# A change to a kernel

A Trainium2 kernel in raw Bass. Each change is traced through the code before it is run; then its result is given, and at the end why.

## The inputs

From the reference program:

~~~python
D_MODEL = 1024
BATCH = 1
SEQ = 512
DEPTH = 2
GRID_W = 64
CTX_LEN = 256
HEAD_DIM = 64
A_HEADS = 8
A_KV_HEADS = 2
B_HEADS = 8
WIN_R = 8
WIN_C = 16
C_HEADS = 4
C_DK = 128
C_DV = 128
CONV_K = 5
CHUNK = 64
Q_BLOCK = 128
D_FF = 4 * D_MODEL
N_BRANCH = 3
ROPE_BASE = 10000.0
EPS = 1e-6
A_Q = A_HEADS * HEAD_DIM
A_KV = A_KV_HEADS * HEAD_DIM
B_W = B_HEADS * HEAD_DIM
C_K = C_HEADS * C_DK
C_V = C_HEADS * C_DV
BRANCH_W = A_Q
IN_SPLITS = (A_Q, A_KV, A_KV, B_W, B_W, B_W, 2 * C_K + C_V, C_V, 2 * C_HEADS, 2 * C_HEADS, N_BRANCH * D_MODEL)
IN_OFFSETS = [int(o) for o in np.cumsum(IN_SPLITS)[:-1]]
N_IN = sum(IN_SPLITS)
F32 = jnp.float32
kernel_name = 'hybrid_dit_gqa_natten_gdelta'
_drawn_inputs = setup_inputs
def setup_inputs(seed: int = 0) -> dict:
    key = jax.random.key(seed)
    ks = jax.random.split(key, 24)
    def nrm(k, shape, scale):
        return scale * jax.random.normal(k, shape, F32)
    def gain(k, shape):
        return 1.0 + 0.02 * jax.random.normal(k, shape, F32)
    dt = jnp.exp(jax.random.uniform(ks[10], (DEPTH, 2, C_HEADS), F32, math.log(1e-3), math.log(1e-1)))
    return {
        'x': nrm(ks[0], (BATCH, SEQ, D_MODEL), 1.0),
        'c': nrm(ks[1], (BATCH, D_MODEL), 1.0),
        'ctx': nrm(ks[2], (BATCH, CTX_LEN, D_MODEL), 1.0),
        'c_ctx': nrm(ks[3], (D_MODEL,), 1.0),
        'w_mod': nrm(ks[4], (DEPTH, D_MODEL, 6 * D_MODEL), 0.5 * D_MODEL ** -0.5),
        'b_mod': nrm(ks[5], (DEPTH, 6 * D_MODEL), 0.01),
        'norm_mix': gain(ks[6], (DEPTH, D_MODEL)),
        'w_in': nrm(ks[7], (DEPTH, D_MODEL, N_IN), D_MODEL ** -0.5),
        'q_norm_a': gain(ks[8], (DEPTH, HEAD_DIM)),
        'k_norm_a': gain(ks[9], (DEPTH, HEAD_DIM)),
        'rpb_b': nrm(ks[11], (DEPTH, B_HEADS, 2 * WIN_R - 1, 2 * WIN_C - 1), 0.1),
        'conv_c': nrm(ks[12], (DEPTH, CONV_K, 2 * C_K + C_V), CONV_K ** -0.5),
        'a_log_c': jnp.log(jax.random.uniform(ks[13], (DEPTH, 2, C_HEADS), F32, 1.0, 16.0)),
        'dt_bias_c': dt + jnp.log(-jnp.expm1(-dt)),
        'o_norm_c': gain(ks[14], (DEPTH, C_DV)),
        'w_branch': nrm(ks[15], (DEPTH, N_BRANCH, BRANCH_W, D_MODEL), BRANCH_W ** -0.5),
        'w_out': nrm(ks[16], (DEPTH, D_MODEL, D_MODEL), D_MODEL ** -0.5),
        'norm_ffn': gain(ks[17], (DEPTH, D_MODEL)),
        'w_ffn1': nrm(ks[18], (DEPTH, D_MODEL, D_FF), D_MODEL ** -0.5),
        'w_ffn2': nrm(ks[19], (DEPTH, D_FF, D_MODEL), D_FF ** -0.5),
        'norm_final': gain(ks[20], (D_MODEL,)),
    }
def setup_inputs(seed=0):
    import zlib
    import numpy as np
    out = dict(_drawn_inputs(seed))
    spreads = {}
    factors = {'b_mod': 2.698,
     'norm_mix': 8.0,
     'q_norm_a': 8.0,
     'k_norm_a': 8.0,
     'rpb_b': 23.861,
     'o_norm_c': 8.0,
     'norm_ffn': 4.414,
     'norm_final': 8.768}
    for name, (base, spread) in spreads.items():
        noise = np.random.default_rng([zlib.crc32(name.encode()), seed]).standard_normal(out[name].shape)
        drawn = base * np.exp(spread * noise) if base else spread * noise
        out[name] = jnp.asarray(drawn.astype(out[name].dtype))
    for name, factor in factors.items():
        out[name] = (out[name] * factor).astype(out[name].dtype)
    return out
~~~

## The kernel

This version passes the check below. Parts that the changes do not touch are left out, as marked.

~~~python
from contextlib import ExitStack
import numpy as np
import concourse.bass as bass
from concourse import mybir
F32 = mybir.dt.float32
F32R = mybir.dt.float32r
ALU = mybir.AluOpType
ACT = mybir.ActivationFunctionType
AX = mybir.AxisListType
P = 128
D = 1024
KC = D // P
LAT, CTX = 512, 256
TOK = LAT + CTX
TT, LT = TOK // P, LAT // P
DEPTH = 2
GRID_W, ROWS = 64, LAT // 64
HD = 64
A_H, A_KV, B_H, C_H = 8, 2, 8, 4
WIN_R, WIN_C = 8, 16
CONV = 5
FF = 4 * D
# ... lines 23 to 29 left out
GF = 4
HALF = P // 2
# ... lines 32 to 34 left out
C_ID, C_ONE, C_BLK, C_ROT, C_UI, C_LI, C_TRI, C_IDH, C_COS, C_SIN, C_MASK = (
# ... lines 36 to 41 left out
    same = (i[:, None] // 64) == (i[None, :] // 64)
# ... lines 43 to 50 left out
    row, col = (i % HALF)[:, None], np.arange(HALF)[None, :]
# ... lines 52 to 56 left out
    pair = (i % HD) // 2
# ... lines 58 to 64 left out
        c0 = np.clip(col - WIN_C // 2, 0, GRID_W - WIN_C)
# ... lines 66 to 73 left out
    def mark(self, *key, by=1):
        self.n += by
        self.book[(self.name,) + key] = self.n
        return self.sem, by
    def at(self, *key):
        if self.book["final"]:
            return self.sem, self.book[(self.name,) + key]
        return self.sem, 1
def program(nc, a, out, x_store, skew, bias_rows, z_store, book):
    book["final"] = book.get("final", False)
    with ExitStack() as ctx:
        def sb(name, shape):
            return ctx.enter_context(nc.sbuf_tensor(name, shape, F32))
# ... lines 87 to 91 left out
        modcs = sb("modcs", [P, 2, 48, 2])
        gains = sb("gains", [P, 2, 2, KC, 2])
        small = sb("small", [P, 64])
        eps = sb("eps", [P, 2])
# ... lines 96 to 109 left out
        hh, hl = (ctx.enter_context(nc.sbuf_tensor(n, [P, KC, TOK], F32R)) for n in ("hh", "hl"))
# ... lines 111 to 122 left out
        fh, fl = (nc.alloc_sbuf_tensor_at(n, [P, 2, GF, TOK], F32R, offset=r_at + 4 * o)
# ... lines 124 to 129 left out
        PS = [ctx.enter_context(nc.psum_tensor(f"ps{i}", [P, 1024], F32)) for i in range(4)]
# ... lines 131 to 138 left out
        ident, ones, blk, rot = (cst[:, c:c + P] for c in (C_ID, C_ONE, C_BLK, C_ROT))
# ... lines 140 to 142 left out
        rs_n, sq_n, ht = r(15360, TOK), r(N0, 2, TOK), r(N0 + 2 * TOK, 3, TOK)
        ftmp = r(4 * GF * TOK, 2, TOK)
        xT = r(XT0, KC, TOK)
# ... lines 146 to 164 left out
        baT = r(9216, TOK)
# ... lines 166 to 181 left out
        mh, ml = (nc.alloc_sbuf_tensor_at(n, [P, KC, TOK], F32R, offset=r_at + 4 * o) for n, o in (("mh", 0), ("ml", S0)))
# ... lines 183 to 186 left out
        tiles = ([4, 5, 0, 1, 2, 3], [5, 4, 3, 2, 1, 0])
        masks = {k: cst[:, C_TRI + HALF * n:C_TRI + HALF * n + HALF] for n, k in enumerate(("UI", "LI", "US", "LS"))}
        ident_half = cst[:, C_IDH:C_IDH + HALF]
        NG = FF // P // GF
# ... lines 191 to 196 left out
        m_cum, m_strict, m_aq = ("UI", "LI"), ("LS", "US"), ("UI", "LI")
        def want_out(l, t):
            return l == 0 or t < LT
        def square_home(k):
# ... lines 201 to 206 stand in the diff
            return v.unsqueeze(1).to_broadcast([P, C_H, HALF])
        def along(v, n=P):
            return v.unsqueeze(2).to_broadcast([v.shape[0], v.shape[1], n])
        def power(d, i):
# ... lines 211 to 223 left out
        act_done, dve_done, pool_done, pe_done = sig("act_done"), sig("dve_done"), sig("pool_done"), sig("pe_done")
# ... lines 225 to 228 left out
        def take(pe, *key):
            n = turn["n"]
            turn["n"] += 1
            book[("ps",) + key] = n
            if n >= 4:
                pe.wait_ge(ps_free[n % 4], 2 * (n // 4))
            return PS[n % 4]
        def full(*key):
            n = book.get(("ps",) + key, 0) if book["final"] else 0
            return ps_full[n % 4], n // 4 + 1
        def filled(*key):
            return ps_full[book[("ps",) + key] % 4], 1
        def pair(*key):
            return PS[book.get(("ps",) + key, 0) % 4]
        def runs(n):
            return ((0, CUT), (CUT, TOK)) if n == TOK else ((0, n),)
        def landing(n):
            return LAT - CUT if n == TOK else 0
        def landed(n, *key):
            return pair(*key)[:, landing(n):landing(n) + n]
        def spread_at(n):
            return LAT - n // 2
        def free(*key, by=2):
            return ps_free[book.get(("ps",) + key, 0) % 4], by
# ... lines 253 to 255 left out
        def read_first(*key):
# ... lines 257 to 269 left out
        def cols(w, l, c0, n=P, r0=0, rn=KC):
            return w[l, r0 * P:(r0 + rn) * P, c0:c0 + n].rearrange("(k p) n -> p k n", p=P)
        c_order = [4, 5, 6, 7, 8, 9, 10, 11, 0, 1, 2, 3]
# ... lines 273 to 315 left out
        for n, (l, name, i, kn, pieces, split_) in enumerate(slots):
# ... lines 317 to 341 left out
        def weights(pe, l, name, i=0):
            pe.wait_ge(*pool_done.at("wlo", l, name, i))
            s = where[l, name, i][2] % NSPL
            return slot_view(wh, s, l, name, i), slot_view(wl, s, l, name, i)
# ... lines 346 to 348 left out
        def _(pe):
# ... lines 350 to 363 left out
            def project_abreast(jobs, ntok, ready, rhs=None):
                rh, rl = rhs or (hh, hl)
                homes = [take(pe, *key)[:, landing(ntok):landing(ntok) + ntok] for key, _ in jobs]
                def products(i, k):
                    key, (ah, al) = jobs[i]
                    for t0, t1 in runs(ntok):
                        to = homes[i][:, t0:t1]
                        mm(to, ah[:, k, :], rh[:, k, t0:t1], start=(k == 0), stop=False)
                        mm(to, ah[:, k, :], rl[:, k, t0:t1], start=False, stop=False)
                        last = mm(to, al[:, k, :], rh[:, k, t0:t1], start=False, stop=(k == KC - 1))
                    return last
                for k in range(ABREAST):
                    pe.wait_ge(*ready(k))
                    for i in range(len(jobs)):
                        products(i, k)
                for i, (key, _) in enumerate(jobs):
                    for k in range(ABREAST, KC):
                        if i == 0:
                            pe.wait_ge(*ready(k))
                        last = products(i, k)
                    last.then_inc(*filled(*key))
# ... lines 385 to 421 left out
            def attention(l):
# ... lines 423 to 425 left out
                for p in range(len(work) + 2):
# ... lines 427 to 454 left out
                    if p >= 2:
# ... lines 456 to 468 left out
                        for b in range(nk):
                            for u in range(2):
                                c0 = HD * (u if br == "A" else 2 * hp + u)
# ... lines 472 to 479 left out
                    if 1 <= p <= len(work):
                        br, hp, t = work[p - 1]
                        nk = key_tiles(br, t)
                        for u in range(2):
                            pe.wait_ge(*act_done.at("exp", l, p - 1, u))
                            for b in range(nk):
                                to = PS[2][:, 512 * u + P * b:512 * u + P * b + P] if b < 4 else \
# ... lines 487 to 499 left out
            def delta_decays(l, s, d):
                pe.wait_ge(*pool_done.at("R", l, s, d))
                ps = take(pe, "bc", l, s, d)
                rows = [flat(rbuf[d])[lo:lo + HALF, :] for lo in (0, HALF)]
# ... lines 504 to 506 left out
            def key_products(ps, right, l, s):
                for d in range(2):
                    for h in range(C_H):
                        for lo in (0, HALF):
                            c0, o = tiles[d][s] * P + lo, 512 * d + h * HALF
# ... lines 512 to 533 left out
            def inverse_products(l, s, i):
                ps = take(pe, "X", l, s, i)
                for d in range(2):
# ... lines 537 to 542 left out
                    last.then_inc(*(filled("X", l, s, i) if d else pe_done.mark("X", l, s, i)))
# ... lines 544 to 549 left out
                    turned[0] = mod_steps[l][point]
                    modulation(*turned[0])
            def quarter_sums(ps, sq, n, start=True, stop=True):
                w = n // 4
# ... lines 554 to 561 stand in the diff
                    last = mm(ps[:, c0 + g * w:c0 + g * w + w], pick, rows[lo:lo + HALF, 0:w], start=True, stop=True)
                return last
            def norm(l, which, ntok):
                ps = take(pe, "ss", l, which)
                for k in (KC - 3, KC - 2, KC - 1):
                    pe.wait_ge(*(dve_done.at("sum", l, which, k) if k == KC - 3 else act_done.at("sq", l, which, k)))
                    last = quarter_sums(ps, sq_n[:, 0, :] if k == KC - 3 else square_home(k), ntok,
                                        start=(k == KC - 3), stop=(k == KC - 1))
                last.then_inc(*pe_done.mark("ss", l, which))
                pe.wait_ge(*dve_done.at("rs", l, which))
                spread(ps, rs_n, ntok).then_inc(*filled("ss", l, which))
            pe.wait_ge(*consts_in.at())
            for l in range(DEPTH):
# ... lines 575 to 581 left out
                if l == 0:
                    def params(ll):
                        pe.wait_ge(*params_in.at(ll))
                        ps = take(pe, "params", ll)
                        tr(ps[:, 0:P], prow[:, :], ident).then_inc(*filled("params", ll))
# ... lines 587 to 589 left out
                    for t in range(TT):
                        last = mm(ps[:, t * P:t * P + P], small[:, 16 + t:17 + t].to_broadcast([P, P]), ident,
                                  start=True, stop=True)
                    last.then_inc(*filled("ss", 0, "mix"))
                    pe.wait_ge(*act_done.at("ccol"))
                    modulation(0, 0)
                    for cb in range(4):
# ... lines 597 to 606 stand in the diff
                for p in range(2, 15):
                    if p < 12:
                        j = c_order[p]
                        project(("c", l, j), weights(pe, l, "c", j), conv_cols(l, j))
# ... lines 611 to 615 left out
                    if p == 2:
                        pe.wait_ge(*read("baT", l))
# ... lines 618 to 660 left out
                for s in range(TT):
                    more, out_wanted = s + 1 < TT, want_out(l, tiles[0][s])
                    xs, aqs, qds = xbuf[s % 2], aqbuf[s % 2], qdbuf[s % 3]
                    for d in range(2):
# ... lines 665 to 667 left out
                        for h in range(C_H):
                            for c, lo in enumerate((0, HALF)):
                                c0 = 512 * c + h * HALF
# ... lines 671 to 677 left out
                    for c in range(2):
                        n = 2 * s + c
                        S = state[:, n % 2, :, :]
                        rows = [slice(HALF * cc, HALF * cc + HALF) for cc in (c, 1 - c)]
                        chunk = (c, 1 - c)
# ... lines 683 to 690 left out
                        for d in range(2):
                            pe.wait_ge(*read("kcd", l, s, d))
                            pe.wait_ge(*(read_first("so", l, n - 1, d) if n else dve_done.at("S0", l)))
                        for h in range(C_H):
                            for d in range(2):
                                ins = mm(new[d][:, h * P:h * P + P], cdbuf[d][:, chunk[d], h, :], S[:, 4 * d + h, :],
                                         start=False, stop=(h == C_H - 1))
                        ins.then_inc(*filled("vn", l, n))
                        if more and c:
                            inverse_products(l, s + 1, 1)
                        if more:
# ... lines 702 to 707 stand in the diff
                        for h in range(C_H):
                            for d in range(2):
                                ins = mm(so[d][:, h * P:h * P + P], kbuf[d][rows[d], h, :], vnbuf[d][rows[d], h, :],
# ... lines 711 to 723 stand in the diff
                            for d in range(2):
                                pe.wait_ge(*pool_done.at("AQ", l, s, d))
                            for h in range(C_H):
                                for d in range(2):
                                    ins = mm(o[d][:, h * P:h * P + P], aqs[d][rows[d], h, :], vnbuf[d][rows[d], h, :],
                                             start=False, stop=(h == C_H - 1))
                                    if h == C_H - 1:
                                        ins.then_inc(*filled("so", l, n, d))
# ... lines 732 to 780 left out
                for x in range(24):
                    project(("gate", l, x), weights(pe, l, "gate", x), nt)
                    slot_read(l, "gate", x, "gate", l, x)
                    n = branches[x // 8]
                    project(("br", l, x), weights(pe, l, "br", x), nt, rhs=(ohi[n], olo[n]), kn=4,
                            ready=(lambda k: dve_done.at("olo", l, n, k)) if x % 8 == 0 else None)
                    slot_read(l, "br", x, "br", l, x)
# ... lines 788 to 806 stand in the diff
                            project(("ff1", l, i), weights(pe, l, "ff1", i), nt)
                            slot_read(l, "ff1", i, "ff1", l, i)
                    if g:
                        b = (g - 1) % 2
                        pe.wait_ge(*dve_done.at("flo", l, GF * g - 1))
# ... lines 812 to 820 stand in the diff
                    last = tr(ps[:, k * P:k * P + P], fin_T[:, k, t * P:t * P + P], ident)
                return last
            def token_sums(ps, sq, start, stop):
                for t in range(LT):
                    last = mm(ps[:, 4 * t:4 * t + 4], sq[:, t * P:t * P + P], ones[:, 0:4], start=start and t == 0,
                              stop=stop and t == LT - 1)
                return last
            pe.wait_ge(*dve_done.at("sum", DEPTH, "fin", KC - 2))
# ... lines 829 to 840 left out
        def attention_scalar(eng, l):
            work = att_pairs(l)
            def exps(p, u):
# ... lines 844 to 851 left out
                nc.scalar.activation(prob[br][p % 2][:, u, 0:n], score_ps(l, p)[u][:, 0:n], ACT.Exp,
                                     bias=stat[:, sl, 0:1], accum_out=stat[:, sl, 1:2])\
# ... lines 854 to 921 left out
        def _(act):
            A = nc.scalar.activation
            def square(l, which, ntok, k):
                act.wait_ge(*(read("out", l, k) if which == "ffn" else read("ff2", l - 1, NG - 1, k)))
# ... lines 926 to 931 stand in the diff
            def norm(l, which, ntok, first=0):
                if first == 0:
                    root_table()
                for k in range(first, KC):
                    square(l, which, ntok, k)
                if which == "ffn":
                    high(l, "ff1", 2, ahead=0)
                if l and which == "mix":
                    high(l, "ba", ahead=0)
                if l == 0 and which == "mix":
                    act.wait_ge(*full("ss", l, which))
                    A(rs_n[:, 0:ntok], pair("ss", l, which)[:, 0:ntok], ACT.Copy).then_inc(*free("ss", l, which))
                else:
                    act.wait_ge(*pe_done.at("ss", l, which))
                    A(rs_n[:, 0:ntok // 4], pair("ss", l, which)[:, 0:ntok // 4], ACT.Sqrt, scale=1.0 / D, bias=eps[:, 0:1])\
                        .then_inc(*act_done.mark("root", l, which))
                if l == 0 and which == "mix":
                    high(l, "ba", ahead=0)
                if which == "ffn" or l == 0:
                    act.wait_ge(*dve_done.at("gain", l, int(which == "ffn")))
                w = int(which == "ffn")
                for k in range(KC):
                    if k % 2 == 0:
                        act.wait_ge(*dve_done.at("scaled", l, which, k))
                        for t0, t1, c in spans(ntok):
                            A(hh[:, k, t0:t1], ht[:, k % 3, t0:t1], ACT.Identity, bias=modcs[:, l, 24 * w + k, c:c + 1])\
                                .then_inc(*act_done.mark("hhi", l, which, k))
                    else:
                        act.wait_ge(*dve_done.at("scaled", l, which, k))
                        for t0, t1, c in spans(ntok):
                            A(ht[:, k % 3, t0:t1], ht[:, k % 3, t0:t1], ACT.Identity, scale=gains[:, l, w, k, c:c + 1],
                              bias=modcs[:, l, 24 * w + k, c:c + 1]).then_inc(*act_done.mark("aff", l, which, k))
                        act.wait_ge(*act_done.at("aff", l, which, k))
                        A(hh[:, k, 0:ntok], ht[:, k % 3, 0:ntok], ACT.Copy).then_inc(*act_done.mark("hhi", l, which, k))
# ... lines 966 to 970 left out
            def high(l, name, i=0, ahead=2, cap=None):
                last = where[l, name, i][2] + ahead
                last = min(last, len(order) - 1 if cap is None else where[cap][2])
                while sent[0] <= last:
                    n, slot = sent[0], order[sent[0]]
                    w = raw_weights(act, *slot)
                    if slot[1:] == ("qa", 0):
                        act.wait_ge(*full("mod", *later_mods[slot[0]][-1]))
                    if n >= NSPL:
                        act.wait_ge(*full(*book.get(("last",) + order[n - NSPL], ("x", 0))))
                    A(slot_view(wh, n % NSPL, *slot), w, ACT.Copy).then_inc(*act_done.mark("whi", *slot))
                    sent[0] += 1
# ... lines 983 to 991 left out
            act.wait_ge(*dve_done.at("eps"))
            act.wait_ge(*act_done.at("xsq", TT - 1))
            A(small[:, 8:8 + TT], small[:, 0:TT], ACT.Sqrt, scale=1.0 / D, bias=eps[:, 0:1]).then_inc(*act_done.mark("root0"))
            act.wait_ge(*cond_in.at())
            act.wait_ge(*dve_done.at("ccol0"))
# ... lines 997 to 1005 stand in the diff
                        .then_inc(*free("ba", l, by=1))
                    act.wait_ge(*dve_done.at("absa", l))
                    A(gtmp[:, :, :], gtmp[:, :, :], ACT.Exp, scale=-1.0).then_inc(*act_done.mark("expa", l))
# ... lines 1009 to 1169 left out
                for j in range(5):
                    n = TOK if j >= 4 else nt
                    act.wait_ge(*full("ass", l, j))
                    A(arr[:, 0:n], pair("ass", l, j)[:, 0:n], ACT.Sqrt, scale=1.0 if j < 4 else 1.0 / HD,
                      bias=eps[:, 1:2] if j < 4 else eps[:, 0:1])\
# ... lines 1175 to 1208 left out
                for x in range(24):
                    high(l, "gate", x)
                    act.wait_ge(*full("gate", l, x))
                    if x >= 2:
                        act.wait_ge(*dve_done.at("merge", l, x - 2))
                    A(gsig[:, x % 2, 0:nt], landed(nt, "gate", l, x), ACT.Sigmoid).then_inc(*free("gate", l, x))
                    if 1 <= x < 9:
                        branch_high(l, (x - 1) // 4, (x - 1) % 4)
                    if x == 23:
                        high(l, "out", 1, ahead=0)
# ... lines 1219 to 1231 stand in the diff
                    if j >= 2:
                        act.wait_ge(*dve_done.at("flo", l, j - 2))
                    else:
                        act.wait_ge(*dve_done.at("h", l, "ffn", KC - 1))
                    f = ftmp[:, j % 2, 0:nt]
                    A(f, landed(nt, "ff1", l, j), ACT.Relu).then_inc(*free("ff1", l, j))
                    act.wait_ge(*dve_done.at("fsq", l, j))
                    A(fh[:, j // GF % 2, j % GF, 0:nt], f, ACT.Copy).then_inc(*act_done.mark("fhi", l, j))
                    if j % GF == GF - 1 and j >= GF:
                        for i in range(4):
# ... lines 1242 to 1255 stand in the diff
            act.wait_ge(*full("ssf"))
            A(small[:, 0:4 * LT], pair("ssf")[:, 0:4 * LT], ACT.Sqrt, scale=1.0 / D, bias=eps[:, 0:1])\
                .then_inc(*free("ssf"))
            act.wait_ge(*dve_done.at("rsf"))
# ... lines 1260 to 1264 left out
        def _(dve):
            V = nc.vector
            def square_sum(l, which, ntok, k):
                dve.wait_ge(*act_done.at("sq", l, which, k))
                dve.wait_ge(*(dve_done.at("sum", l, which, k - 1) if k > 1 else act_done.at("sq", l, which, 0)))
                V.tensor_tensor(sq_n[:, 0, 0:ntok], sq_n[:, 0, 0:ntok], square_home(k)[:, 0:ntok], ALU.add)\
                    .then_inc(*dve_done.mark("sum", l, which, k))
# ... lines 1272 to 1274 left out
            def norm(l, which, ntok):
# ... lines 1276 to 1281 left out
                rs = rs_n
                if (l, which) != (0, "mix"):
                    rs = pair("ss", l, which)[:, spread_at(ntok):spread_at(ntok) + ntok]
                w = int(which == "ffn")
                dve.wait_ge(*dve_done.at("gain", l, w))
                for k in range(KC + 1):
# ... lines 1288 to 1295 left out
                    elif k < KC:
                        for t0, t1, c in spans(ntok):
                            V.scalar_tensor_tensor(out=ht[:, k % 3, t0:t1], in0=xT[:, k, t0:t1],
                                                   scalar=gains[:, l, w, k, c:c + 1], in1=rs[:, t0:t1],
                                                   op0=ALU.mult, op1=ALU.mult).then_inc(*dve_done.mark("scaled", l, which, k))
                    if k:
                        m = k - 1
                        dve.wait_ge(*act_done.at("hhi", l, which, m))
                        if m % 2 == 0:
                            for t0, t1, c in spans(ntok):
                                V.scalar_tensor_tensor(out=hl[:, m, t0:t1], in0=ht[:, m % 3, t0:t1],
                                                       scalar=modcs[:, l, 24 * w + m, c:c + 1],
                                                       in1=hh[:, m, t0:t1].bitcast(F32), op0=ALU.add, op1=ALU.subtract)\
                                    .then_inc(*dve_done.mark("h", l, which, m))
# ... lines 1310 to 1315 stand in the diff
                    if p < len(work):
                        br, hp, t = work[p]
                        n = key_tiles(br, t) * P
                        dve.wait_ge(*pe_done.at("S", l, p))
                        for u in range(2):
                            ps, sl = score_ps(l, p)[u], 2 * (p % 4) + u
                            if br == "B" and t < LT:
                                h = 2 * hp + u
                                dve.wait_ge(*pool_done.at("E", l, h))
# ... lines 1325 to 1375 left out
            for l in range(DEPTH):
                nt = TOK if l == 0 else LAT
                pcol, modc = pcols[:, l, :], modcs[:, l, :, :]
                if l == 0:
                    def params(ll):
                        dve.wait_ge(*full("params", ll))
                        V.tensor_copy(pcols[:, ll, :], pair("params", ll)[:, 0:P]).then_inc(*free("params", ll))
# ... lines 1383 to 1388 left out
                    V.reciprocal(small[:, 16:16 + TT], small[:, 8:8 + TT]).then_inc(*dve_done.mark("rs0"))
                    params(0)
                    for cb in range(4):
# ... lines 1392 to 1398 stand in the diff
                    V.tensor_tensor(gt[:, :, :], pair("ba", l)[:, 0:96].rearrange("p (t n) -> p t n", t=TT)[:, :, 8:16],
                                    abc[:, 1, :].unsqueeze(1).to_broadcast([P, TT, 8]), ALU.add)\
                        .then_inc(*free("ba", l, by=1))
                    dve.wait_ge(*read("ba", l))
                    V.scalar_tensor_tensor(out=gtmp[:, :, :], in0=gt[:, :, :], scalar=-1.0, in1=gt[:, :, :],
                                           op0=ALU.mult, op1=ALU.max).then_inc(*dve_done.mark("absa", l))
                    dve.wait_ge(*act_done.at("expa", l))
                    V.tensor_scalar(gtmp[:, :, :], gtmp[:, :, :], 1.0, None, ALU.add).then_inc(*dve_done.mark("1+e", l))
# ... lines 1407 to 1578 left out
                to = TT if l == 0 else LT
# ... lines 1580 to 1630 left out
                for x in range(24):
# ... lines 1632 to 1641 left out
                    else:
                        V.memset(small[:, 63:64], 0.0).then_inc(*dve_done.mark("merge", l, x))
# ... lines 1644 to 1646 left out
                def residual(key, j, gate):
                    dve.wait_ge(*full(*key))
                    sp_ = spans(nt)
                    for t0, t1, c in sp_:
                        V.scalar_tensor_tensor(out=xT[:, j, t0:t1], in0=landed(nt, *key)[:, t0:t1],
# ... lines 1652 to 1665 stand in the diff
                            f = ftmp[:, j % 2, 0:nt]
                            dve.wait_ge(*read("ff1", l, j))
                            V.tensor_tensor(f, f, f, ALU.mult).then_inc(*dve_done.mark("fsq", l, j))
                            if j % GF:
                                low(l, j - 1)
                        low(l, GF * g + GF - 1)
                    if g:
# ... lines 1673 to 1684 stand in the diff
            for t in range(1, LT, 2):
                dve.wait_ge(*full("fin", t))
                V.tensor_scalar(r(16384 + 1024 * t, 1024), pair("fin", t)[:, :], small[:, 16 + 4 * t:17 + 4 * t], None,
                                ALU.mult).then_inc(*free("fin", t))
        @block.gpsimd
        def _(pool):
# ... lines 1691 to 1695 left out
            def params(l):
                if l:
                    pool.wait_ge(*full("params", l - 1))
                rows = lambda v: v.rearrange("(k p) -> k p", p=P)
# ... lines 1700 to 1800 left out
                        pool.wait_ge(*(pe_done.at("S", l, 2 * s - 1, d, 0) if want_out(l, tiles[0][s - 1])
                                       else full("so", l, 2 * s - 1, d)))
# ... lines 1803 to 1954 left out
~~~

## The check

Each version is built for the chip and then run in the instruction-level simulator with its race detector on. The run must end, and the outputs must be finite and agree with the reference within bounds. A version can fail by a data race, a semaphore race, a deadlock, NaN or inf, wrong values, a read of memory that it has not written, or a refusal by the build. The simulator fills memory that was never written with NaN and refuses most reads of bytes that still belong to an earlier tile.

## Change 1, to the kernel above

~~~diff
--- before.py
+++ after.py
@@ -201,6 +201,12 @@
             return sq_n[:, k // 6, :] if k in (0, 6) else ht[:, k % 3, :]
         def conv_cols(l, j):
             return TOK if l == 0 or j >= 4 else LAT
+        def in_parts(l, which):
+            return (l, which) in ((0, "ffn"), (1, "mix"))
+        def token_part(q):
+            return ((0, LAT), (LAT, TOK))[q]
+        def quarter_home(q):
+            return rs_n[:, LAT // 4 * q:LAT // 4 * q + (LAT, CTX)[q] // 4]
         def flat(v):
             return v.rearrange("p a b -> p (a b)")
         def over_heads(v):
@@ -554,8 +560,65 @@
                 for g in range(4):
                     last = mm(ps[32 * g:32 * g + 32, 0:w], ones[:, 0:32], sq[:, g * w:g * w + w], start=start, stop=stop)
                 return last
-            def spread(ps, rows, n):
-                w, c0 = n // 4, spread_at(n)
+            def part_sums(l, which, ps, q):
+                t0, t1 = token_part(q)
+                for k in (KC - 3, KC - 2, KC - 1):
+                    pe.wait_ge(*(dve_done.at("sum", l, which, k, q) if k == KC - 3 else act_done.at("sq", l, which, k, q)))
+                    last = quarter_sums(ps[:, t0:t1], (sq_n[:, 0, :] if k == KC - 3 else square_home(k))[:, t0:t1], t1 - t0,
+                                        start=(k == KC - 3), stop=(k == KC - 1))
+                last.then_inc(*pe_done.mark("ss", l, which, q))
+            def part_spread(l, which, ps, q):
+                t0, t1 = token_part(q)
+                pe.wait_ge(*dve_done.at("rs", l, which, q))
+                last = spread(ps[:, t0:t1], quarter_home(q), t1 - t0, 0)
+                last.then_inc(*(filled("ss", l, which) if q else pe_done.mark("spread", l, which)))
+            def tail_and_lead(tail, weights_of, rhs, l, which, lead, lead_weights, kn=KC, m0=lambda i: 0):
+                (rh, rl), homes = rhs, [take(pe, *key) for key in tail]
+                ps = take(pe, "ss", l, which)
+                for q in range(2):
+                    t0, t1 = token_part(q)
+                    for i, key in enumerate(tail):
+                        ah, al = (v[:, :, m0(i):m0(i) + P] for v in weights_of(i))
+                        to = homes[i][:, t0:t1]
+                        for k in range(kn):
+                            mm(to, ah[:, k, :], rh[:, k, t0:t1], start=(k == 0), stop=False)
+                            mm(to, ah[:, k, :], rl[:, k, t0:t1], start=False, stop=False)
+                            last = mm(to, al[:, k, :], rh[:, k, t0:t1], start=False, stop=(k == kn - 1))
+                        last.then_inc(*(filled(*key) if q else pe_done.mark("part", *key)))
+                        if q and i < 2:
+                            (part_sums, part_spread)[i](l, which, ps, 0)
+                homes, both = [], []
+                def products(i, k, q):
+                    t0, t1 = runs(TOK)[q]
+                    (ah, al), to = both[i], homes[i][:, t0:t1]
+                    mm(to, ah[:, k, :], hh[:, k, t0:t1], start=(k == 0), stop=False)
+                    mm(to, ah[:, k, :], hl[:, k, t0:t1], start=False, stop=False)
+                    return mm(to, al[:, k, :], hh[:, k, t0:t1], start=False, stop=(k == KC - 1))
+                def begin(i):
+                    both.append(lead_weights(i))
+                    homes.append(take(pe, *lead[i])[:, landing(TOK):landing(TOK) + TOK])
+                begin(0)
+                for k in range(KC):
+                    pe.wait_ge(*dve_done.at("h", l, which, k, 0))
+                    products(0, k, 0)
+                    if k == 0:
+                        begin(1)
+                    products(1, k, 0)
+                    if k == 1:
+                        part_sums(l, which, ps, 1)
+                    if k == 4:
+                        part_spread(l, which, ps, 1)
+                begin(2)
+                for k in range(KC):
+                    products(2, k, 0)
+                for i, key in enumerate(lead):
+                    for k in range(KC):
+                        if i == 0:
+                            pe.wait_ge(*dve_done.at("h", l, which, k))
+                        last = products(i, k, 1)
+                    last.then_inc(*filled(*key))
+            def spread(ps, rows, n, c0=None):
+                w, c0 = n // 4, spread_at(n) if c0 is None else c0
                 for g in (0, 2, 1, 3):
                     lo = HALF * (g // 2)
                     pick = ident[lo:lo + HALF, 32 * g:32 * g + 1].to_broadcast([HALF, P])
@@ -597,10 +660,10 @@
                         if cb < 3:
                             modulation(0, cb + 1)
                         modulation_columns(0, cb)
-                else:
-                    norm(l, "mix", TOK)
-                first = [(("c", l, c_order[p]), weights(pe, l, "c", c_order[p])) for p in range(2)]
-                project_abreast(first + [(("baT", l), weights(pe, l, "ba"))], TOK, lambda k: dve_done.at("h", l, "mix", k))
+                if l == 0:
+                    first = [(("c", l, c_order[p]), weights(pe, l, "c", c_order[p])) for p in range(2)]
+                    project_abreast(first + [(("baT", l), weights(pe, l, "ba"))], TOK,
+                                    lambda k: dve_done.at("h", l, "mix", k))
                 for p in range(2):
                     slot_read(l, "c", c_order[p], "c", l, c_order[p])
                 slot_read(l, "ba", 0, "baT", l)
@@ -702,6 +765,13 @@
                             power_products(l, s + 1, 2 * c)
                         so = [take(pe, "so", l, n, d) for d in range(2)]
                         o = [so[d][rows[d], 512:1024] for d in range(2)]
+                        if out_wanted:
+                            for d in range(2):
+                                pe.wait_ge(*pool_done.at("qd", l, s, d))
+                            for h in range(C_H):
+                                for d in range(2):
+                                    mm(o[d][:, h * P:h * P + P], qds[d][:, chunk[d], h, :], S[:, 4 * d + h, :],
+                                       start=(h == 0), stop=False)
                         pe.wait_ge(*read("vn", l, n))
                         for d in range(2):
                             pe.wait_ge(*pool_done.at("kd", l, s, d))
@@ -711,13 +781,6 @@
                                          start=True, stop=True)
                                 if h == C_H - 1:
                                     ins.then_inc(*(pe_done.mark("S", l, n, d, 0) if out_wanted else filled("so", l, n, d)))
-                        if out_wanted:
-                            for d in range(2):
-                                pe.wait_ge(*pool_done.at("qd", l, s, d))
-                            for h in range(C_H):
-                                for d in range(2):
-                                    mm(o[d][:, h * P:h * P + P], qds[d][:, chunk[d], h, :], S[:, 4 * d + h, :],
-                                       start=(h == 0), stop=False)
                         if more:
                             inverse_products(l, s + 1, 2 * c)
                         if out_wanted:
@@ -788,19 +851,24 @@
                 project_abreast([(("out", l, i), weights(pe, l, "out", i)) for i in range(2)], nt,
                                 lambda k: dve_done.at("mlo", l, k), rhs=(mh, ml))
                 for i in range(8):
-                    if i >= 2:
+                    if 2 <= i < (5 if l == 0 else 8):
                         project(("out", l, i), weights(pe, l, "out", i), nt, rhs=(mh, ml))
                     slot_read(l, "out", i, "out", l, i)
+                if l == 0:
+                    tail_and_lead([("out", l, i) for i in range(5, 8)], lambda i: weights(pe, l, "out", 5 + i), (mh, ml),
+                                  l, "ffn", [("ff1", l, i) for i in range(3)], lambda i: weights(pe, l, "ff1", i))
                 if l == DEPTH - 1:
                     pe.wait_ge(*params_in.at(DEPTH))
                     ps = take(pe, "params", DEPTH)
                     tr(ps[:, 0:KC], prow[0:KC, :], ident[0:KC, 0:KC]).then_inc(*filled("params", DEPTH))
-                norm(l, "ffn", nt)
+                if l:
+                    norm(l, "ffn", nt)
                 for g in range(NG + 1):
                     if g < NG:
-                        if g == 0:
+                        if g == 0 and l:
                             project_abreast([(("ff1", l, i), weights(pe, l, "ff1", i)) for i in range(3)], nt,
                                           lambda k: dve_done.at("h", l, "ffn", k))
+                        if g == 0:
                             for i in range(3):
                                 slot_read(l, "ff1", i, "ff1", l, i)
                         for i in range(max(GF * g, 3), GF * g + GF):
@@ -812,9 +880,19 @@
                         for i in range(4):
                             w = weights(pe, l, "ff2", 4 * (g - 1) + i)
                             for u in range(2):
+                                if l == 0 and g == NG and 2 * i + u >= 5:
+                                    continue
                                 project(("ff2", l, g - 1, 2 * i + u), w, nt, rhs=(fh[:, b, :, :], fl[:, b, :, :]),
                                         kn=GF, m0=u * P)
                             slot_read(l, "ff2", 4 * (g - 1) + i, "ff2", l, g - 1, 2 * i + 1)
+                        if l == 0 and g == NG:
+                            b = (g - 1) % 2
+                            tail_and_lead([("ff2", l, g - 1, j) for j in range(5, KC)],
+                                          lambda i: weights(pe, l, "ff2", 4 * (NG - 1) + (5 + i) // 2),
+                                          (fh[:, b, :, :], fl[:, b, :, :]), 1, "mix",
+                                          [("c", 1, c_order[p]) for p in range(2)] + [("baT", 1)],
+                                          lambda i: weights(pe, 1, "ba") if i == 2 else weights(pe, 1, "c", c_order[i]),
+                                          kn=GF, m0=lambda i: P * ((5 + i) % 2))
             def turn_final(ps, t, ks):
                 for k in ks:
                     pe.wait_ge(*act_done.at("fin", k))
@@ -926,6 +1004,49 @@
                 if k in (4, 5, 7):
                     act.wait_ge(*dve_done.at("sum", l, which, k - 3))
                 A(square_home(k)[:, 0:ntok], xT[:, k, 0:ntok], ACT.Square).then_inc(*act_done.mark("sq", l, which, k))
+            def square_part(l, which, k, q):
+                t0, t1 = token_part(q)
+                act.wait_ge(*(read if q else read_first)(*(("out", l, k) if which == "ffn" else ("ff2", l - 1, NG - 1, k))))
+                if k in (5, 7):
+                    act.wait_ge(*dve_done.at("sum", l, which, k - 3))
+                A(square_home(k)[:, t0:t1], xT[:, k, t0:t1], ACT.Square).then_inc(*act_done.mark("sq", l, which, k, q))
+            def root_part(l, which, q):
+                act.wait_ge(*pe_done.at("ss", l, which, q))
+                n = (LAT, CTX)[q]
+                A(quarter_home(q), pair("ss", l, which)[:, token_part(q)[0]:token_part(q)[0] + n // 4], ACT.Sqrt,
+                  scale=1.0 / D, bias=eps[:, 0:1]).then_inc(*act_done.mark("root", l, which, q))
+            def affine_part(l, which, k, q):
+                t0, t1 = token_part(q)
+                w, key = int(which == "ffn"), (l, which, k) if q else (l, which, k, q)
+                bias = modcs[:, l, 24 * w + k, q:q + 1]
+                if k == 0 and q == 0:
+                    act.wait_ge(*dve_done.at("gain", l, w))
+                act.wait_ge(*dve_done.at("scaled", *key))
+                if k % 2 == 0:
+                    A(hh[:, k, t0:t1], ht[:, k % 3, t0:t1], ACT.Identity, bias=bias).then_inc(*act_done.mark("hhi", *key))
+                else:
+                    A(ht[:, k % 3, t0:t1], ht[:, k % 3, t0:t1], ACT.Identity, scale=gains[:, l, w, k, q:q + 1], bias=bias)\
+                        .then_inc(*act_done.mark("aff", *key))
+                    act.wait_ge(*act_done.at("aff", *key))
+                    A(hh[:, k, t0:t1], ht[:, k % 3, t0:t1], ACT.Copy).then_inc(*act_done.mark("hhi", *key))
+            def norm_tail(l, which, first, second, third):
+                for k in range(KC - 3, KC):
+                    square_part(l, which, k, 0)
+                root_part(l, which, 0)
+                square_part(l, which, KC - 3, 1)
+                high(*first, ahead=0)
+                square_part(l, which, KC - 2, 1)
+                high(*second, ahead=0)
+                for k in range(KC):
+                    affine_part(l, which, k, 0)
+                    if k == 2:
+                        square_part(l, which, KC - 1, 1)
+                    if k == 4:
+                        root_part(l, which, 1)
+                    if k == 5:
+                        high(*third, ahead=0)
+                for k in range(KC):
+                    affine_part(l, which, k, 1)
             def root_table():
                 act.wait_ge(*dve_done.at("eps"))
                 A(small[:, 62:63], eps[:, 0:1], ACT.Sqrt)
@@ -997,9 +1118,8 @@
             A(ccol[:, :, 0:2].rearrange("p k c -> p c k"), craw_c[:, :, :], ACT.Silu).then_inc(*act_done.mark("ccol"))
             for l in range(DEPTH):
                 nt = TOK if l == 0 else LAT
-                if l:
-                    high(l, "c", c_order[0], ahead=1)
-                norm(l, "mix", TOK, first=KC if l == 0 else 6)
+                if l == 0:
+                    norm(l, "mix", TOK, first=KC)
                 def decays(l):
                     act.wait_ge(*full("ba", l))
                     A(bg[:, :, 0:8], pair("ba", l)[:, 0:96].rearrange("p (t n) -> p t n", t=TT)[:, :, 0:8], ACT.Sigmoid)\
@@ -1219,13 +1339,16 @@
                     if x >= 17:
                         merged_high(l, x - 17)
                 merged_high(l, KC - 1)
-                for i in range(8):
-                    high(l, "out", i)
+                for i in range(8 if l else 6):
+                    high(l, "out", i, cap=None if l else (l, "out", 7))
                     if i == 0:
                         root_table()
                     else:
                         square(l, "ffn", nt, i - 1)
-                norm(l, "ffn", nt, first=7)
+                if l == 0:
+                    norm_tail(l, "ffn", *((l, "ff1", i) for i in range(3)))
+                else:
+                    norm(l, "ffn", nt, first=7)
                 for j in range(FF // P):
                     high(l, "ff1", j)
                     act.wait_ge(*full("ff1", l, j))
@@ -1242,14 +1365,18 @@
                             high(l, "ff2", j + 1 - 2 * GF + i)
                 after = (1, "mix", TOK) if l == 0 else (DEPTH, "fin", LAT)
                 for i in range(4):
-                    high(l, "ff2", FF // P - GF + i)
+                    high(l, "ff2", FF // P - GF + i, cap=None if l else (l, "ff2", FF // P - 1))
                     if i == 0:
                         root_table()
                     else:
                         for k in (2 * i - 2, 2 * i - 1):
+                            if l == 0 and k == KC - 3:
+                                continue
                             square(*after, k)
                             if l == DEPTH - 1:
                                 final_gain(k)
+                if l == 0:
+                    norm_tail(*after[:2], (1, "c", c_order[0]), (1, "c", c_order[1]), (1, "ba", 0))
             for k in (KC - 2, KC - 1):
                 square(DEPTH, "fin", LAT, k)
                 final_gain(k)
@@ -1310,6 +1437,75 @@
                         else:
                             V.tensor_tensor(hl[:, m, 0:ntok], ht[:, m % 3, 0:ntok], hh[:, m, 0:ntok].bitcast(F32),
                                             ALU.subtract).then_inc(*dve_done.mark("h", l, which, m))
+            def residual_part(key, l, j, gate, q):
+                t0, t1 = token_part(q)
+                dve.wait_ge(*(full(*key) if q else pe_done.at("part", *key)))
+                V.scalar_tensor_tensor(out=xT[:, j, t0:t1], in0=pair(*key)[:, t0:t1],
+                                       scalar=modcs[:, l, gate + j, q:q + 1], in1=xT[:, j, t0:t1],
+                                       op0=ALU.mult, op1=ALU.add).then_inc(*free(*key, by=1))
+            def sum_part(l, which, q):
+                t0, t1 = token_part(q)
+                k = KC - 3
+                dve.wait_ge(*act_done.at("sq", l, which, k, q))
+                dve.wait_ge(*dve_done.at("sum", l, which, k - 1))
+                V.tensor_tensor(sq_n[:, 0, t0:t1], sq_n[:, 0, t0:t1], square_home(k)[:, t0:t1], ALU.add)\
+                    .then_inc(*dve_done.mark("sum", l, which, k, q))
+            def root_inverse(l, which, q):
+                dve.wait_ge(*act_done.at("root", l, which, q))
+                V.reciprocal(quarter_home(q), quarter_home(q)).then_inc(*dve_done.mark("rs", l, which, q))
+            def scaled_part(l, which, k, q):
+                t0, t1 = token_part(q)
+                w, key = int(which == "ffn"), (l, which, k) if q else (l, which, k, q)
+                rs = pair("ss", l, which)[:, t0:t1]
+                if k == 0:
+                    dve.wait_ge(*(full("ss", l, which) if q else pe_done.at("spread", l, which)))
+                if k >= 3:
+                    dve.wait_ge(*dve_done.at("h", *((l, which, k - 3) if q else (l, which, k - 3, q))))
+                if k % 2:
+                    V.tensor_tensor(ht[:, k % 3, t0:t1], xT[:, k, t0:t1], rs, ALU.mult).then_inc(*dve_done.mark("scaled", *key))
+                else:
+                    V.scalar_tensor_tensor(out=ht[:, k % 3, t0:t1], in0=xT[:, k, t0:t1], scalar=gains[:, l, w, k, q:q + 1],
+                                           in1=rs, op0=ALU.mult, op1=ALU.mult).then_inc(*dve_done.mark("scaled", *key))
+            def low_part(l, which, k, q):
+                t0, t1 = token_part(q)
+                w, key = int(which == "ffn"), (l, which, k) if q else (l, which, k, q)
+                dve.wait_ge(*act_done.at("hhi", *key))
+                if k % 2 == 0:
+                    V.scalar_tensor_tensor(out=hl[:, k, t0:t1], in0=ht[:, k % 3, t0:t1], scalar=modcs[:, l, 24 * w + k, q:q + 1],
+                                           in1=hh[:, k, t0:t1].bitcast(F32), op0=ALU.add, op1=ALU.subtract)\
+                        .then_inc(*dve_done.mark("h", *key))
+                else:
+                    V.tensor_tensor(hl[:, k, t0:t1], ht[:, k % 3, t0:t1], hh[:, k, t0:t1].bitcast(F32), ALU.subtract)\
+                        .then_inc(*dve_done.mark("h", *key))
+            def norm_tail(l, which, keys, at, gate):
+                residual_part(keys[0], at, KC - 3, gate, 0)
+                square_sum(l, which, TOK, KC - 4)
+                residual_part(keys[1], at, KC - 2, gate, 0)
+                sum_part(l, which, 0)
+                residual_part(keys[2], at, KC - 1, gate, 0)
+                residual_part(keys[0], at, KC - 3, gate, 1)
+                root_inverse(l, which, 0)
+                residual_part(keys[1], at, KC - 2, gate, 1)
+                sum_part(l, which, 1)
+                dve.wait_ge(*dve_done.at("gain", l, int(which == "ffn")))
+                for k in range(KC + 1):
+                    if k < KC:
+                        scaled_part(l, which, k, 0)
+                    if k:
+                        low_part(l, which, k - 1, 0)
+                    if k == 2:
+                        residual_part(keys[2], at, KC - 1, gate, 1)
+                    if k == 5:
+                        root_inverse(l, which, 1)
+                for q in range(2):
+                    if q:
+                        for k in range(KC + 1):
+                            if k < KC:
+                                scaled_part(l, which, k, 1)
+                            if k:
+                                low_part(l, which, k - 1, 1)
+                    dve.wait_ge(*dve_done.at("scaled", *((l, which, KC - 1) if q else (l, which, KC - 1, q))))
+                    V.memset(small[:, 61:62], 0.0).then_inc(*free("ss", l, which, by=1))
             def attention(l):
                 work = att_pairs(l)
                 for p in range(len(work) + 2):
@@ -1392,7 +1588,8 @@
                         modulation(0, cb)
                         modulation_columns(0, cb)
                     norm_gain(0, 0)
-                norm(l, "mix", TOK)
+                if l == 0:
+                    norm(l, "mix", TOK)
                 def decays(l):
                     dve.wait_ge(*read_first("ba", l))
                     dve.wait_ge(*abc_in.at(l))
@@ -1652,14 +1849,17 @@
                                                scalar=modc[:, gate + j, c:c + 1], in1=xT[:, j, t0:t1],
                                                op0=ALU.mult, op1=ALU.add).then_inc(*free(*key, by=2 // len(sp_)))
                 dve.wait_ge(*x_back.at(l))
-                for j in range(KC):
+                for j in range(KC if l else KC - 3):
                     residual(("out", l, j), j, 16)
                     if 2 <= j < KC - 1:
                         square_sum(l, "ffn", nt, j - 1)
+                if l == 0:
+                    norm_tail(l, "ffn", [("out", l, j) for j in range(KC - 3, KC)], l, 16)
                 if l == DEPTH - 1:
                     dve.wait_ge(*full("params", DEPTH))
                     V.tensor_copy(pcols[:, 0, 0:KC], pair("params", DEPTH)[:, 0:KC]).then_inc(*free("params", DEPTH))
-                norm(l, "ffn", nt)
+                if l:
+                    norm(l, "ffn", nt)
                 for g in range(NG + 1):
                     if g < NG:
                         for j in range(GF * g, GF * g + GF):
@@ -1673,12 +1873,16 @@
                         for j in range(KC):
                             if g > 1:
                                 dve.wait_ge(*read("ff2", l, g - 2, j))
+                            if l == 0 and g == NG and j >= KC - 3:
+                                continue
                             if g == NG and l == DEPTH - 1 and j == KC - 1:
                                 square_sum(DEPTH, "fin", nt, KC - 2)
                             residual(("ff2", l, g - 1, j), j, 40)
                             if g == NG and 2 <= j < KC - 1:
                                 after = (1, "mix", TOK) if l == 0 else (DEPTH, "fin", LAT)
                                 square_sum(*after, j - 1)
+                if l == 0:
+                    norm_tail(1, "mix", [("ff2", l, NG - 1, j) for j in range(KC - 3, KC)], l, 40)
             dve.wait_ge(*read("ssf"))
             V.reciprocal(small[:, 16:16 + 4 * LT], small[:, 0:4 * LT]).then_inc(*dve_done.mark("rsf"))
             dve.wait_ge(*dve_done.at("rsf"))
~~~

### Trace

1. Hunks in order.
- Helpers: `in_parts` (no printed caller), `token_part` (0:512, 512:768) and `quarter_home` (`rs_n` 0:128 and 128:192).
- PE: adds `part_sums`, `part_spread` and `tail_and_lead`. `spread` gains a `c0` argument.
- PE layer start: `norm` and the abreast projection for layer 1 leave.
- PE delta: the `qd` products move ahead of the `vn` wait and the state products, in the `so` pairs.
- PE out and ff2: in layer 0 outputs 5..7 go into `tail_and_lead`.
- ACT: adds part versions of square, root and affine. `norm_tail` replaces two norms, and `high` gets caps.
- DVE: adds part versions of residual, sum, inverse, scaled and low. `norm_tail` frees `ss` with two `memset`s of `small[:, 61:62]`. The loops shrink to `KC - 3`.

2. Delta move. Can the moved product read `S` too early? The `new` products just above read the same `S`, after `read_first("so", l, n - 1, d)`. The `qd` wait moved with its block. The `o` products write columns 512:1024 and the state products write 0:512, in a different bank. `start=(h == 0)` still comes before the AQ products, which use `start=False`. The `S` mark now comes later on PE than the `qd` reads, which only strengthens it. Whether pool signals `qd` for tile s without needing the first S mark of that tile stands in lines left out. The printed pool wait is for `2 * s - 1`, the tile before. Nothing fails here.

3. PSUM slots in the out tail. Let out0 take n. Then out4 is n+4, out5..7 are n+5..n+7, and `ss` is n+8, the slot of out4. DVE frees out4 in the short loop before `norm_tail`. The leads take n+9..n+11, the slots of out5..7. Each is freed by `residual_part(..., q)` with `by=1` for q = 0 and 1, 2 in all, as `take` needs. `ss` gets two increments from the `memset`s. `ps_full` gets one increment per key: the q = 0 parts use `pe_done.mark("part", ...)`.

4. Sums. DVE loop j = 2, 3, 4 makes sums 1, 2, 3. The tail makes 4, then 5 in parts. ACT makes squares 0..4 in `range(6)` for out. For ff2, i = 3 gives k = 4 and skips 5. Squares 5, 6, 7 use `ht[2]`, `sq_n[1]`, `ht[1]`. Square 5 waits sum 2 and square 7 waits sum 4, the previous users of those homes. Columns 0:512 and 512:768 are disjoint. `scaled_part` for q = 0 writes only 0:512, after the spread that follows the PE sums. The q = 1 squares stay intact until `full("ss")`. These close.

5. Is there a cycle? First trips:
- PE runs the q = 0 parts of out5..7, then out5 q = 1, then `part_sums(0)`, which needs sum 5 part 0 and squares 5..7 part 0. DVE gives all three q = 0 residuals before any q = 1 residual, so this proceeds.
- ACT root 0 and DVE `root_inverse` 0 precede PE `part_spread(0)`, which follows out6 q = 1. DVE reaches that inverse after `full(out5)` only.
- In the lead, PE at k = 1 runs `part_sums(1)`, needing square 7 part 1. ACT makes it after affine 2, from the residual DVE runs at its k = 2, which needs out7, already issued.
- ACT root 1 follows affine 4. DVE inverse 1 comes at k = 5 after low 4. PE `part_spread(1)` comes at k = 4 after `h` 4. No cycle.
- The lead weights are made by `high` first and second before the affines, third at k = 5. PE asks for the third only at `begin(2)`, after k = 7.

6. Lead banks. `runs(TOK)[0]` is 0:CUT, shifted by LAT-CUT, so it ends at column 512. The second run starts there. CUT is at most 512 for the offset to be nonnegative, so `h` part 0 covers run 0. Each run has its own bank and its own `start`. Closed.

7. Keys. The q = 1 marks of `h`, `scaled` and `hhi` keep the unsuffixed names, so PE's `dve_done.at("h", l, which, k)` resolves. `sum` 5, `ss`, `root` and `rs` exist only with q for these norms, and printed readers use q. Gains: the earlier DVE `norm` waited the same `gain` with no `norm_gain` call between it and the residual loop in the printed lines, so moving ahead to the tail finds it marked.

8. Overlap of regions. `root_part(0)` writes `rs_n` (from 15360) while out6 and out7 still read `mh` and `ml`. `mh` is 0:6144. `ml` starts at S0, which is left out, so that overlap cannot be decided. For ff2, `fh` and `fl` hold 4*GF*TOK = 12288 columns and `ftmp` ends at 13824. That makes an overlap with `rs_n` unlikely, though the offsets of `fh` and `fl` stand in lines left out.

9. Spread. `quarter_sums` puts results in partitions 32g. `spread` picks them with `ident[lo:lo + HALF, ...]` and `rows[lo:lo + HALF, 0:w]`, `lo = HALF * (g // 2)`. K is 64, and the operands start at partition 0 for g = 0, 1 and at 64 for g = 2, 3. These are two different row tiles of the array. The outputs cover all 128 partitions.
- Before, n = 768: w = 192, c0 = 512 - 384 = 128. Groups 0, 1 fill 128:512 (bank 0). Groups 2, 3 fill 512:896 (bank 1).
- Before, n = 512: c0 = 256. Groups 0, 1 fill 256:512 and groups 2, 3 fill 512:768. Again there is one row tile per bank.
- After, q = 0: `spread(ps[:, t0:t1], quarter_home(q), t1 - t0, 0)` gives w = 128 and c0 = 0. In the order (0, 2, 1, 3) the writes go to 0:128, 256:384, 128:256 and 384:512, all in bank 0, with row tiles 0, 64, 0, 64.
- After, q = 1: w = 64, writes within 512:768, all in bank 1, alternating row tiles.

10. Does anything order those writes? There is no wait inside the loop of `spread`; only `last` carries an increment. Queue order is not enough: "PSUM — Partial Sum Buffer" in the Trainium skill says different row tiles may not access one bank at the same time, that software must synchronise them, and that two such writes into one bank × quadrant were measured to raise a collision even for separate columns. "TensorE: Matmul & The Clock Gate" says matmuls on distinct row groups run concurrently, starting about 4 ns apart. Each here streams 128 or 64 columns, so neighbours overlap.

11. Does other printed code share a bank that way? The attention output uses `PS[2][:, 512 * u ...]`, one bank per u. The delta block uses `c0 = 512 * c + h * HALF` with `lo` tied to c. State products use one `rows[d]` per `so[d]`. The `qd` products have K = 128 and overlap every row group. No printed line puts two row tiles in one bank unordered; step 9 does.

12. Weighing. Slots, counts, marks and wait order close, and arithmetic values are intact. The fault is the unordered pair of row-tile writes in one PSUM bank, first met in layer 0's `part_spread(l, which, ps, 0)`, and it occurs on every schedule. The uncertainty is whether the detector flags two TensorE writes with disjoint columns. The left-out S0 is a smaller doubt. The forecast is a PSUM bank conflict.

Verdict before the run: it fails with a data race (chance of passing: 40 in 100).

### Result

The version failed with a data race.

~~~text
PsumBankConflict: PSUM bank conflict (core 0): PE WRITE(ps3) and the earlier PE WRITE(ps3) both use PSUM bank 6, partitions 0-31, and nothing orders them: the earlier instruction is PE instruction #7825 and engine PE is only synchronized with PE instructions through #7800. PSUM collision: two Tensor Engine matmuls from different row tiles (stationary operands at SBUF partitions 0 and 64, tiling mode 64x128) write the same PSUM bank quadrant (partitions 0-127 and 0-127) without ordering. The PE array runs different row tiles of one tiling mode concurrently; on trn2 this is NRT error 1004 (PSUM_COLLISION) at 4 or more fp32 columns per matmul and silently wrong sums at 1-2 columns.
Prior Instruction I-9232 :  PE Matmult wait:S[dve_done]>=459 out=[dt.float32@ps3_set:[[1024, 128], [1, 128]]] in=[dt.float32@R_set+15360:[[27648, 64], [1, 128]], dt.float32@cst_set:[[2208, 64], [0, 128]]] start_tensor_calc=True stop_tensor_calc=True tile_size=(64, 128) tile_position=(0, 0) 
Current Instruction I-9233 :  PE Matmult out=[dt.float32@ps3_set+256:[[1024, 128], [1, 128]]] in=[dt.float32@R_set+1784832:[[27648, 64], [1, 128]], dt.float32@cst_set+141376:[[2208, 64], [0, 128]]] start_tensor_calc=True stop_tensor_calc=True tile_size=(64, 128) tile_position=(64, 0) 
~~~

## Trying a fix

Step 9 found it. Bank 6 is the first bank of `ps3`: #7825 (I-9232, group 0, columns from 0, row tile 0) and I-9233 (group 2, columns from 256, row tile 64) are the q = 0 `spread`. The repair must give all four groups one row tile; contracting over all 128 partitions does.

~~~diff
--- before.py
+++ after.py
@@ -621,7 +621,6 @@
                 w, c0 = n // 4, spread_at(n) if c0 is None else c0
                 for g in (0, 2, 1, 3):
-                    lo = HALF * (g // 2)
-                    pick = ident[lo:lo + HALF, 32 * g:32 * g + 1].to_broadcast([HALF, P])
-                    last = mm(ps[:, c0 + g * w:c0 + g * w + w], pick, rows[lo:lo + HALF, 0:w], start=True, stop=True)
+                    pick = ident[:, 32 * g:32 * g + 1].to_broadcast([P, P])
+                    last = mm(ps[:, c0 + g * w:c0 + g * w + w], pick, rows[:, 0:w], start=True, stop=True)
                 return last
             def norm(l, which, ntok):
~~~

With K = 128 each product uses the whole array, so queue order suffices within a bank, for both q and both part norms. Column 32g of `ident` still selects partition 32g. The other rows were already read by the half products and are finite, since `quarter_sums` fills all partitions. Counts and space stay the same. The remaining risk is a fault hidden later: the lead weights, the ff2 tail, or layer 1. The trace leaves some of that on left-out lines. Chance of passing: 77 in 100.

The patched version passed the check.

The pass confirms that one row tile for all four groups cures the fault in the simulator; the patched version was not run on a chip. Every part of the change stays. The shared `spread` was patched, so the `ffn` norm of layer 1 also gives up its two row tiles, which could overlap safely in separate banks. The sentence that the repair must give all four groups one row tile is too strict: keeping the two row tiles in separate banks, or a wait between their writes, would also meet the rule. No other printed place needs mending.

## Why change 1 failed

What decides the case is the PSUM page of the Trainium skill: two TensorE writes from different row tiles of one tiling mode must not meet unordered in one bank × quadrant.

Before the change `spread_at` kept them apart. With 768 tokens the groups filled columns 128:512 and 512:896, with 512 tokens 256:512 and 512:768, so each row tile had its own bank. Passing 0 for `c0` took that away.

The PSUM page measured error 1004 at 4 or more columns per matmul. These matmuls write 128 or 64, so the same error is to be expected on a chip.

The trace in hindsight. The forecast was right, and for the right cause. Steps 9 and 10 decided it, and they hold on the layout and on the missing order. The result settles step 12's doubt whether the detector flags two TensorE writes in disjoint columns: it does. Step 10 overstates its source in one point. The PSUM page reports disjoint columns for pairs of different engines; for two TensorE writes from different row tiles it gives the error by columns per matmul. The conclusion stands all the same, since the message reports the conflict at `ps3_set` and `ps3_set+256`. Step 8 left S0 open. Step 7 rested on left-out lines for the gain order, step 2 on the left-out pool code, and step 11 spoke only for printed lines, since the matmul calls of `key_products` are left out. Step 11 also calls the `PS[2]` writes the attention output. The printed lines only show that they follow the wait for `exp` and give each key tile `b` its own 128 columns, and their matmul calls are left out as well, so that name is not supported. The patched version leaves those places as they were and shows no simulator fault there.

To carry over. When a change moves the outputs of matmuls that use only some of the array's rows, such as K = 64 or K = 32, list for each its operand start partition, its PSUM bank and the quadrants it writes. Writes from two row tiles of one tiling mode may go to one bank × quadrant only if something beyond queue order, such as a wait, orders them, even when their columns are disjoint and both run on TensorE.
